# Hybrid transformer layer with attention, short convolution, gated linear attention and MLP

A Trainium2 kernel in raw Bass, and a series of changes to it. Each change is traced through the code, then its result is given.

The kernel runs four engine streams side by side through the weight phases BR, GT, WO, UP and DN, each a loop over trips of `n` weight panels. The sync engine loads panels into four slots of `raw`, ScalarE rounds each into `hi`, VectorE writes the remainder into `lo`, and TensorE multiplies both against the split activations into PSUM. The `Phase` class computes each threshold on `landed`, `hi_ready`, `lo_ready` and `panel_used` as an expression that is linear in the trip `i`, with constants fixed by the panel `q`. VectorE orders its own dependent instructions through the semaphore `vec`: `link` counts an increment in `chain`, and `linked(i)` waits for `i * chain[1] + (chain[0] + chain[2])`. PSUM sets 0 and 1 are handed back to TensorE through `set_free`.

## The inputs

The reference program's inputs, by name, type and shape:

~~~text
x: float32 [1, 256, 2048]
meta_tokens: float32 [16, 2048]
norm1_g: float32 [1, 2048]
w_in: float32 [1, 2048, 15384]
fox_b_f: float32 [1, 8]
gate_b: float32 [1, 6144]
conv_w: float32 [1, 3, 1024]
gla_w_g2: float32 [1, 16, 512]
gla_b_g: float32 [1, 512]
gla_norm_g: float32 [1, 1024]
w_a_o: float32 [1, 1024, 2048]
w_b_o: float32 [1, 1024, 2048]
w_c_o: float32 [1, 1024, 2048]
w_o: float32 [1, 2048, 2048]
norm2_g: float32 [1, 2048]
w_up: float32 [1, 2048, 11264]
mlp_conv_w: float32 [1, 3, 11264]
w_down: float32 [1, 5632, 2048]
final_norm_g: float32 [2048]
~~~

## The kernel

This version passes the check below. Parts that the changes do not touch are left out, as marked.

~~~python
from contextlib import ExitStack
import concourse.bass as bass
from concourse import mybir
ALU = mybir.AluOpType
ACT = mybir.ActivationFunctionType
F32 = mybir.dt.float32
F32R = mybir.dt.float32r
AX_X = mybir.AxisListType.X
P = 128
EPS = 1e-6
NEG = -1e30
SLOTS = 4
LOOK = 3
KJ = 4
COLS = 256
YP = 4
class Phase:
    def __init__(self, prev, trips, segments):
        self.trips, self.n = trips, sum(segments)
        self.base = prev.base + prev.trips * prev.n if prev else SLOTS
        self.land0 = [prev.land0[s] + prev.trips * prev.uses[s] for s in range(SLOTS)] if prev else [0] * SLOTS
        last = min(segments[-1], prev.segments[-1]) if prev else SLOTS
        self.segments = segments
        self.place = [(m, s) for m, length in enumerate(segments) for s in range(length)]
        self.back = [last if m == 0 else segments[m - 1] for m, _ in self.place]
        self.uses = [1 + sum(1 for length in segments if length > s) for s in range(SLOTS)]
    def wrap(self, i, q):
        return (i, q) if q < self.n else (i + 1, q - self.n)
    def slot(self, q):
        return self.place[q % self.n][1]
    def panel(self, i, q):
        return i * self.n + (self.base + q)
    def before(self, i, q):
        return self.panel(i, q) - self.back[q % self.n] + 1
    def landed(self, i, q):
        i, q = self.wrap(i, q)
        m, s = self.place[q]
        loads = 1 + sum(1 for length in self.segments[:m + 1] if length > s)
        return (i * self.uses[s]) * 16 + 16 * (self.land0[s] + loads)
def hybrid_layer(nc, x, meta_tokens, norm1_g, w_in, fox_b_f, gate_b, conv_w, gla_w_g2, gla_b_g,
                 gla_norm_g, w_a_o, w_b_o, w_c_o, w_o, norm2_g, w_up, mlp_conv_w, w_down,
                 final_norm_g, out):
    _, SEQ, D = x.shape
    META = meta_tokens.shape[0]
    T = META + SEQ
    KT = D // P
    FH = fox_b_f.shape[1]
    CONV_K, CH = conv_w.shape[1:]
    FW = w_a_o.shape[1]
    RANK, GK = gla_w_g2.shape[1:]
    GH = GK // P
    GV = w_c_o.shape[1]
    DFF = w_down.shape[1]
    FT = DFF // P
    BKT = FW // P
    Q0 = META - (CONV_K - 1)
    NQ = T - Q0
    QM = META - Q0
    C0 = Q0 - (CONV_K - 1)
    NC = T - C0
    SB = 8
    LEVELS = (64, 32, 16, 8)
    LV = len(LEVELS)
    NA, NB = 3 * P + META, 4 * P
    NSB = T // SB
    DV = GV // GH
    assert META == 2 * SB and SEQ == 2 * P and FW == CH == GV == 8 * P and DV == 2 * P and CONV_K == 3
    FOX_Q = 0
    FOX_K = FOX_Q + FW
    FOX_V = FOX_K + FW
    FOX_F = FOX_V + FW
    SC_B = FOX_F + FH
    SC_C = SC_B + CH
    SC_H = SC_C + CH
    GLA_Q = SC_H + CH
    GLA_K = GLA_Q + GK
    GLA_V = GLA_K + GK
    GLA_R = GLA_V + GV
    GLA_LR = GLA_R + GV
    GATES = GLA_LR + RANK
    SM_LR, SM_N = 32, 48
    BR = Phase(None, GH, [4] * 9)
    GT = Phase(BR, D // COLS, [4, 4, 4, 3, 3])
    WO = Phase(GT, D // COLS // 2, [4, 4])
    UP = Phase(WO, DFF // COLS, [4, 4])
    DN = Phase(UP, D // COLS // 2, [4, 4, 3, 4, 4, 3])
    BR_SET, BR_PER = (1, 1), (4, 4)
    GT_SET = tuple(BR_SET[s] + BR.trips * BR_PER[s] for s in range(2))
    WO_SET = tuple(GT_SET[s] + GT.trips * 3 for s in range(2))
    UP_SET = tuple(WO_SET[s] + WO.trips for s in range(2))
    DN_SET = tuple(UP_SET[s] + UP.trips for s in range(2))
    with ExitStack() as ctx:
        def sem(name):
            return ctx.enter_context(nc.semaphore(name))
        keep = ExitStack()
        def sb(name, shape, dt=F32, scope=None):
            return (scope or keep).enter_context(nc.sbuf_tensor(name, shape, dt))
        ps = ctx.enter_context(nc.psum_tensor("ps", [P, 8, 512], F32))
        AUX = [ps[:, 4 + b, :] for b in range(4)]
        def pset(s, n):
            return ps[:, 4:7:2, 0:n] if s == 2 else ps[:, 2 * s:2 * s + 2, 0:n]
# ... lines 102 to 109 left out
        NPAR = BG + GH
# ... lines 111 to 179 left out
        NTRI = NSB * (SB * (SB + 1) // 2)
# ... lines 181 to 260 left out
        def panel(buf, s):
            return buf[:, s, :].rearrange("p (j n) -> p j n", j=KJ)
        def tiles(buf, s, j, n):
            return buf[:, s, j * COLS + n * P:j * COLS + (n + 1) * P]
        tri_at = [NSB * sum(SB - u for u in range(r)) for r in range(SB)]
        def tri_r(r):
            return tri[:, tri_at[r]:tri_at[r] + NSB * (SB - r)].rearrange("p (i t) -> p i t", i=NSB)
        def subs(row):
            return row.rearrange("p (i t) -> p i t", t=SB)
        def chunks(row):
            return row[:, META:T].rearrange("p (c t) -> p c t", c=2)
        wi = w_in[0]
        block = ctx.enter_context(nc.Block())
        @block.sync
        def _(sp):
            sp.dma_start(prow[0:KT, 0, :], norm1_g[0].rearrange("(a b) -> a b", b=P)).then_inc(g1_in, 16)
            sp.dma_start(xa[:], meta_tokens).then_inc(g1_in, 16)
            for c in range(4):
                cols = slice(c * KJ * P, (c + 1) * KJ * P)
                sp.dma_start(xb[:, :, cols], x[0, :, cols].rearrange("(b p) n -> p b n", p=P)).then_inc(x_in[c], 16)
            sp.wait_ge(narrow_zero, 1)
            nwk = nw[:, 0:KT * SM_N].rearrange("p (k n) -> p k n", n=SM_N)
            sp.dma_start(nwk[:, :, 0:FH], wi[:, FOX_F:FOX_F + FH].rearrange("(k p) n -> p k n", p=P)).then_inc(narrow_in, 16)
            sp.dma_start(nwk[:, :, SM_LR:SM_LR + RANK],
                         wi[:, GLA_LR:GLA_LR + RANK].rearrange("(k p) n -> p k n", p=P)).then_inc(narrow_in, 16)
            sp.dma_start(wg2[:], gla_w_g2[0]).then_inc(small_in, 16)
            sp.dma_start(bf[:], fox_b_f[0].rearrange("(a b) -> a b", b=1)).then_inc(small_in, 16)
            for at, src, rows in ((N2, norm2_g[0], KT), (NF, final_norm_g, KT),
                                  (GB, gate_b[0], 3 * KT), (GN, gla_norm_g[0], 8), (BG, gla_b_g[0], GH)):
                sp.dma_start(prow[at:at + rows, 0, :], src.rearrange("(a b) -> a b", b=P)).then_inc(par_in, 16)
            sp.dma_start(prow[0:CONV_K * CH // P, 1, :], conv_w[0].rearrange("k (a b) -> (k a) b", b=P)).then_inc(par_in, 16)
            for k in range(CONV_K):
                sp.dma_start(prow[0:2 * FT, 2 + k, :], mlp_conv_w[0, k].rearrange("(a b) -> a b", b=P)).then_inc(par_in, 16)
            def load(ph, i, q, w, k0, col):
                sp.wait_ge(lo_ready, ph.before(i, q))
                if k0 == 0:
                    sp.sem_inc(sp_turn, 1)
                s = ph.slot(q)
                parts = 2 if q < SLOTS else 1
                kts = KJ // parts
                for j in range(0, KJ, kts):
                    sp.dma_start(panel(raw, s)[:, j:j + kts, :],
                                 w[(k0 + j) * P:(k0 + j + kts) * P, bass.ds(col, COLS)].rearrange("(j p) n -> p j n", p=P)
                                 ).then_inc(landed[s], 16)
            with sp.Fori(0, BR.trips) as i:
                for q in range(4):
                    sp.wait_ge(lo_ready, BR.before(i, q))
                    s = BR.slot(q)
                    for n, col in enumerate((GLA_Q, GLA_K)):
                        sp.dma_start(panel(raw, s)[:, :, n * P:(n + 1) * P],
                                     wi[q * KJ * P:(q + 1) * KJ * P, bass.ds(i * P + col, P)]
                                     .rearrange("(j p) n -> p j n", p=P)).then_inc(landed[s], 16)
                for p_, col in enumerate((GLA_V, FOX_V, FOX_K, FOX_Q, GLA_R, SC_C, SC_H, SC_B)):
                    for q in range(4):
                        load(BR, i, 4 * (p_ + 1) + q, wi, q * KJ, i * COLS + col)
            with sp.Fori(0, GT.trips) as i:
                for g in range(3):
                    for q in range(4):
                        load(GT, i, 4 * g + q, wi, q * KJ, i * COLS + (GATES + g * D))
                for g, w in enumerate((w_a_o, w_b_o, w_c_o)):
                    for q in range(2):
                        load(GT, i, 12 + 2 * g + q, w[0], q * KJ, i * COLS)
            with sp.Fori(0, WO.trips) as i:
                for q in range(8):
                    load(WO, i, q, w_o[0], (q % 4) * KJ, i * (2 * COLS) + (q // 4) * COLS)
            with sp.Fori(0, UP.trips) as i:
                for q in range(8):
                    load(UP, i, q, w_up[0], (q % 4) * KJ, i * COLS + (q // 4) * DFF)
            with sp.Fori(0, DN.trips) as i:
                for q in range(22):
                    load(DN, i, q, w_down[0], (q % 11) * KJ, i * (2 * COLS) + (q // 11) * COLS)
            for h in range(YP):
                for b in range(2):
                    sp.wait_ge(y_scaled, 2 * h + b + 1)
                    sp.dma_start(out[0, b * P:(b + 1) * P, h * (D // YP):(h + 1) * (D // YP)],
                                 ybuf[:, b, h * (D // YP):(h + 1) * (D // YP)]).then_inc(y_out, 16)
            sp.wait_ge(y_out, 2 * YP * 16)
        @block.gpsimd
        def _(pool):
# ... lines 340 to 360 left out
            def blocks(row, c, width):
                return row.rearrange("p (c i t) -> p c i t", c=c, t=width)
# ... lines 363 to 379 left out
        def _(act):
            def round_panel(ph, i, q):
                s = ph.slot(q)
                act.wait_ge(landed[s], ph.landed(i, q))
                act.wait_ge(panel_used, ph.before(i, q))
                nc.scalar.copy(hi[:, s, :], raw[:, s, :]).then_inc(hi_ready, 1)
            def pair_done(ph, i, q):
                act.wait_ge(panel_used, ph.panel(i, q) + 1)
# ... lines 388 to 391 left out
            def square_input(pair):
                act.wait_ge(xt_copied, pair + 1)
                if pair in (3, 4, 5):
                    act.wait_ge(xsq_sum, pair - 2)
                buf = 0 if pair == 0 else 1 + pair % 2 if pair < 6 else pair - 3
                nc.scalar.activation(sq1[:, buf], hT[:, 2 * pair:2 * pair + 2, :], ACT.Square).then_inc(xt_squared, 1)
            def round_input(pair):
                for kt in (2 * pair, 2 * pair + 1):
                    ins = nc.scalar.activation(xh[:, kt, :], hT[:, kt, :], ACT.Copy, scale=g1[:, kt:kt + 1])
                ins.then_inc(xg_hi, 1)
            for pair in range(KT // 2 - 1):
                square_input(pair)
                if pair == KT // 2 - 2:
                    square_input(pair + 1)
                round_input(pair)
                if pair == 3:
                    act.wait_ge(narrow_in, 32)
                    nc.scalar.copy(nw_h[:], nw[:]).then_inc(narrow_hi, 1)
            round_input(KT // 2 - 1)
            for q in range(LOOK):
                round_panel(BR, 0, q)
            act.wait_ge(par_t, 1)
            nc.scalar.copy(par[:, N2:], ps[:, 2, N2:NPAR])
            nc.scalar.copy(cvw[:].rearrange("p k a -> p (k a)"), ps[:, 2, P:P + CONV_K * CH // P])
            nc.scalar.copy(mcw[:].rearrange("p k a -> p (k a)"), ps[:, 3, 0:CONV_K * 2 * FT]).then_inc(set_free[1], 1)
            act.wait_ge(stat_inv, 1)
            nc.scalar.activation(rstd[:], rinv[:], ACT.Sqrt).then_inc(stat_root, 1)
            act.wait_ge(f_scaled, 1)
            act.wait_ge(small_in, 32)
            nc.scalar.activation(flog, fsc, ACT.Abs, bias=bf[:, 0:1]).then_inc(f_abs, 1)
            act.wait_ge(f_abs, 1)
            nc.scalar.activation(flog, flog, ACT.Exp, scale=-1.0).then_inc(z_exp, 1)
            for n, (g0, g1_) in enumerate(((0, 1), (1, GH))):
                act.wait_ge(z_min, g1_)
                for g in range(g0, g1_):
                    ins = nc.scalar.activation(lall[:, g, :], AUX[g][:, 0:T], ACT.Abs, bias=par[:, BG + g:BG + g + 1])
                ins.then_inc(z_abs, 1)
                act.wait_ge(z_abs, n + 1)
                nc.scalar.activation(lall[:, g0:g1_, :], lall[:, g0:g1_, :], ACT.Exp, scale=-1.0).then_inc(z_exp, 1)
            act.wait_ge(z_exp, 2)
            nc.scalar.activation(lall[:, 0:1, :], lall[:, 0:1, :], ACT.Ln, bias=ones[:, 0:1]).then_inc(z_log, 1)
            nc.scalar.activation(flog, flog, ACT.Ln, bias=ones[0:FH, 0:1]).then_inc(f_log, 1)
            act.wait_ge(z_exp, 3)
            nc.scalar.activation(lall[:, 1:GH, :], lall[:, 1:GH, :], ACT.Ln, bias=ones[:, 0:1]).then_inc(z_log, 1)
            with act.Fori(0, BR.trips) as i:
                for q in range(BR.n):
                    round_panel(BR, i, q + LOOK)
                    if q == 0:
                        act.wait_ge(b_ready, i + 1)
                        nc.scalar.activation(bh[:], ball[:, bass.ds(i, 1), :].rearrange("p a t -> p (a t)"),
                                             ACT.Copy, scale=1.0 / 16).then_inc(bh_ready, 1)
                        act.wait_ge(bh_ready, i + 1)
                        nc.scalar.activation(eb[:], bh[:], ACT.Exp).then_inc(eb_ready, 1)
                    if q == 3:
                        act.wait_ge(tri_sub, i + 1)
                        nc.scalar.activation(tri[:], tri[:], ACT.Exp).then_inc(tri_exp, 1)
                    if q == 4:
                        act.wait_ge(off_sub, i + 1)
                        nc.scalar.activation(ql[:, :, META:T], ql[:, :, META:T], ACT.Abs)
                        nc.scalar.activation(ql[:, LV - 1, 0:META], ql[:, LV - 1, 0:META], ACT.Abs).then_inc(off_abs, 1)
                        nc.scalar.activation(kd[:], kd[:], ACT.Exp, scale=-1.0)
                        act.wait_ge(off_abs, i + 1)
                        nc.scalar.activation(ql[:, :, META:T], ql[:, :, META:T], ACT.Exp, scale=-1.0)
                        nc.scalar.activation(ql[:, LV - 1, 0:META], ql[:, LV - 1, 0:META], ACT.Exp, scale=-1.0).then_inc(off_exp, 1)
                    if q == 8:
                        act.wait_ge(kd_ps, i + 1)
                        nc.scalar.copy(kdtok0[:], AUX[0][0:META, 0:P])
                        nc.scalar.copy(kdtok[:], AUX[0][:, P:2 * P]).then_inc(kdtok_ready, 1)
                    if q == 11:
                        act.wait_ge(gv_ps, i + 1)
                        nc.scalar.copy(gvt[:].rearrange("p c v -> p (c v)"), AUX[2][:, 0:2 * DV])
                        nc.scalar.copy(gvt0[:], AUX[3][0:META, 0:DV]).then_inc(gvt_ready, 1)
                    if q == 13:
                        act.wait_ge(st0_ps, i + 1)
                        nc.scalar.copy(state[:, 0, :], AUX[3][:, 0:DV]).then_inc(st0_ready, 1)
                    if q == 15:
                        act.wait_ge(go_ps, i + 1)
                        nc.scalar.activation(osq[:], ps[:, 5:8:2, Q0:T], ACT.Square)
# ... lines 470 to 504 left out
                    if q == 30:
                        act.wait_ge(pv_ps, i * 2 + 2)
                        nc.scalar.copy(bo_h[:, 0, bass.ds(i * 2, 2), :], ps[:, 5:8:2, Q0:T]).then_inc(oa_hi, 1)
                    if q == BR.n - 1:
                        act.wait_ge(ob_full, i + 1)
                        nc.scalar.copy(bo_h[:, 1, bass.ds(i * 2, 2), :], cy).then_inc(ob_hi, 1)
            nc.scalar.activation(warm[:], ones[:, 0:1], ACT.Sigmoid)
            with act.Fori(0, GT.trips) as i:
                for q in range(GT.n):
                    round_panel(GT, i, q + LOOK)
# ... lines 515 to 521 left out
                    if q == GT.n - 1:
                        act.wait_ge(mix_full, i + 1)
                        nc.scalar.copy(mix_h[:, bass.ds(i * 2, 2), :], mixf[:]).then_inc(mix_hi, 1)
            with act.Fori(0, WO.trips) as i:
                for q in range(WO.n):
                    round_panel(WO, i, q + LOOK)
# ... lines 528 to 536 left out
            def up_trip(i, first):
                for q in range(UP.n):
                    round_panel(UP, i, q + LOOK)
                    if first and q == 1:
                        act.wait_ge(r2_inv, 1)
                        nc.scalar.activation(rstd[:, 0:NQ], rinv[:, 0:NQ], ACT.Sqrt).then_inc(r2_root, 1)
                    if q == 5:
                        act.wait_ge(gate_conv, i + 1)
                        nc.scalar.activation(yg[:], yg[:], ACT.Silu).then_inc(gate_silu, 1)
                    if q == UP.n - 1:
                        act.wait_ge(act_full, i + 1)
                        nc.scalar.copy(act_h[:, bass.ds(i * 2, 2), :], yu[:]).then_inc(act_hi, 1)
            up_trip(0, True)
            with act.Fori(1, UP.trips) as i:
                up_trip(i, False)
            def down_trip(i, last):
                for q in range(DN.n):
# ... lines 554 to 557 left out
                    if q % 11 == 10:
# ... lines 559 to 564 left out
                        ins.then_inc(h3_scaled, 1)
            with act.Fori(0, DN.trips - 1) as i:
                down_trip(i, False)
            down_trip(DN.trips - 1, True)
# ... lines 569 to 571 left out
        def _(dve):
            chain = [0, 0, 0]
            def link(ins):
                chain[2] += 1
                ins.then_inc(vec, 1)
            def linked(i):
                dve.wait_ge(vec, i * chain[1] + (chain[0] + chain[2]))
            def trip(per):
                chain[1], chain[2] = per, 0
            def trips_done(trips):
                assert chain[1] == chain[2], chain
                chain[0] += trips * chain[1]
                chain[1] = chain[2] = 0
            def straight_done():
                chain[0] += chain[2]
                chain[2] = 0
            def split_panel(ph, i, q):
                s = ph.slot(q)
                dve.wait_ge(hi_ready, ph.panel(i, q) + 1)
                nc.vector.tensor_tensor(lo[:, s, :], raw[:, s, :], hi[:, s, :].bitcast(F32),
                                        ALU.subtract).then_inc(lo_ready, 1)
            def pair_done(ph, i, q):
                dve.wait_ge(panel_used, ph.panel(i, q) + 1)
            def root_step(i, n):
                link(nc.vector.tensor_tensor(newt[:, 0:n], rstd[:, 0:n], rstd[:, 0:n], ALU.mult))
                linked(i)
                link(nc.vector.scalar_tensor_tensor(out=newt[:, 0:n], in0=newt[:, 0:n], scalar=-0.5, in1=var[:, 0:n],
                                                    op0=ALU.mult, op1=ALU.mult))
                linked(i)
                link(nc.vector.scalar_tensor_tensor(out=rstd[:, 0:n], in0=newt[:, 0:n], scalar=1.5, in1=rstd[:, 0:n],
                                                    op0=ALU.add, op1=ALU.mult))
                linked(i)
            def evacuate(dst, ph, i, q, st, n, a=0):
                pair_done(ph, i, q)
                r = rs1[:, a:a + n].unsqueeze(1).broadcast_to([P, 2, n])
                nc.vector.tensor_tensor(dst, pset(st, n), r, ALU.mult).then_inc(set_free[st], 1)
# ... lines 608 to 610 left out
            def split_input(pair):
                dve.wait_ge(xg_hi, pair + 1)
                for kt in (2 * pair, 2 * pair + 1):
                    ins = nc.vector.scalar_tensor_tensor(out=xl[:, kt, :], in0=hT[:, kt, :], scalar=g1[:, kt:kt + 1],
                                                         in1=xh[:, kt, :].bitcast(F32), op0=ALU.mult, op1=ALU.subtract)
                ins.then_inc(xg_lo, 1)
# ... lines 617 to 627 left out
            split_input(7)
            split_panel(BR, 0, 0)
            dve.wait_ge(stat_ps, 1)
            link(nc.vector.tensor_scalar(var[:], ps[:, 1, 0:T], 1.0 / D, EPS, ALU.mult, ALU.add))
# ... lines 632 to 642 left out
            nc.vector.tensor_tensor(fsc, ps[0:FH, 0, 0:T], rs1[0:FH, :], ALU.mult).then_inc(f_scaled, 1)
            nc.vector.tensor_tensor(glr, ps[SM_LR:SM_LR + RANK, 0, 0:T], rs1[SM_LR:SM_LR + RANK, :],
                                    ALU.mult).then_inc(set_free[0], 1)
            dve.wait_ge(small_in, 32)
            dve.wait_ge(f_scaled, 1)
            link(nc.vector.tensor_scalar(fmin, fsc, bf[:, 0:1], 0.0, ALU.add, ALU.min))
            dve.wait_ge(set_free[1], 1)
            for g in range(GH):
                dve.wait_ge(z_ps, g + 1)
                nc.vector.tensor_scalar(zall[:, g, :], AUX[g][:, 0:T], par[:, BG + g:BG + g + 1], 0.0, ALU.add, ALU.min).then_inc(z_min, 1)
            split_panel(BR, 0, 1)
            nc.vector.memset(psum_row[:], 1.0)
            nc.vector.memset(gqk[:, 0, 0:Q0], 0.0)
            link(nc.vector.memset(every[:], 0.0))
            linked(0)
            link(nc.vector.memset(subs(every[:])[:, :, 0:1], 1.0))
            split_panel(BR, 0, 2)
            def sum_gates(g):
                for a, b in ((0, META), (META, META + P), (META + P, T)):
                    ins = nc.vector.tensor_tensor_scan(ball[:, g, a:b], zall[:, g, a:b], lall[:, g, a:b], 0.0, ALU.add, ALU.subtract)
                ins.then_inc(b_ready, 1)
            dve.wait_ge(z_min, GH)
            dve.wait_ge(z_log, 1)
            sum_gates(0)
            dve.wait_ge(f_log, 1)
            nc.vector.tensor_tensor_scan(crow[:], fmin, flog, 0.0, ALU.add, ALU.subtract).then_inc(c_ready, 1)
            dve.wait_ge(z_log, 2)
            for g in range(1, GH):
                sum_gates(g)
            dve.wait_ge(c_ready, 1)
            dve.wait_ge(mask_step, 21)
            dve.wait_ge(b_ready, GH)
            straight_done()
            with dve.Fori(0, BR.trips) as i:
                trip(27)
                for q in range(BR.n):
                    split_panel(BR, i, q + LOOK)
                    bs, q16, k16 = subs(bh[:]), subs(gqk[:, 0, :]), subs(gqk[:, 1, :])
                    if q == 0:
                        dve.wait_ge(bh_ready, i + 1)
                    if q == 14:
                        dve.wait_ge(st1_ready, i + 1)
                        link(nc.vector.memset(cst[:].bitcast(F32), 0.0))
                        for h in range(2):
                            ins = nc.vector.tensor_scalar(cneg[:, h, :], crow[:], ident[0:FH, bass.ds(i * 2 + h, 1)], -1.0,
                                                          ALU.mult, ALU.mult)
                        link(ins)
                        linked(i)
                        link(nc.vector.tensor_copy(cst[0:FH], cneg[:]))
                        linked(i)
                        nc.vector.tensor_tensor(cst[32:32 + FH], cneg[:], cst[0:FH].bitcast(F32), ALU.subtract).then_inc(cneg_ready, 1)
                    if q < 3:
                        for r in ((0, 1), (2, 3, 4), (5, 6, 7))[q]:
                            ins = nc.vector.tensor_tensor(tri_r(r), bs[:, :, r:SB], bs[:, :, r:r + 1].broadcast_to([P, NSB, SB - r]),
                                                          ALU.subtract)
                        if q == 2:
                            ins.then_inc(tri_sub, 1)
                    if q == 3:
                        for n, level in enumerate(LEVELS):
                            a = 0 if level == META // 2 else META
                            own = bh[:, a:T].rearrange("p (i t) -> p i t", t=2 * level)
                            nc.vector.tensor_tensor(ql[:, n, a:T].rearrange("p (i t) -> p i t", t=2 * level), own,
                                                    own[:, :, level - 1:level].broadcast_to([P, (T - a) // (2 * level), 2 * level]),
                                                    ALU.subtract)
                        nc.vector.tensor_scalar(kd[:, 0:META], bh[:, 0:META], bh[:, META - 1:META], None, ALU.subtract)
                        nc.vector.tensor_scalar(kd[:, META:META + P], bh[:, META:META + P], bh[:, META + P - 1:META + P], None,
                                                ALU.subtract).then_inc(off_sub, 1)
# ... lines 710 to 775 left out
                    if q in (21, 22):
                        h = q - 21
                        S = AUX[1 + 2 * h]
# ... lines 779 to 827 left out
                        for k in range(CONV_K):
                            for n in range(2):
                                tap = cvw[:, k, bass.ds(i * 2 + n, 1)]
                                if k == 0:
                                    ins = nc.vector.tensor_scalar(cy[:, n, :], cc[:, n, 0:NQ], tap, None, ALU.mult)
                                else:
                                    ins = nc.vector.scalar_tensor_tensor(out=cy[:, n, :], in0=cc[:, n, k:k + NQ], scalar=tap,
                                                                         in1=cy[:, n, :], op0=ALU.mult, op1=ALU.add)
                            link(ins)
                            linked(i)
                    if q == 34:
                        link(nc.vector.tensor_tensor(cy, cy, rs1[:, Q0:T].unsqueeze(1).broadcast_to([P, 2, NQ]), ALU.mult))
                        linked(i)
                    if q == 3:
                        pair_done(BR, i, q)
                        nc.vector.tensor_tensor(gqk[:, 1, :], ps[:, 1, 0:T], rs1[:], ALU.mult)
                        nc.vector.scalar_tensor_tensor(out=gqk[:, 0, Q0:T], in0=ps[:, 0, Q0:T], scalar=float(P) ** -0.5, in1=rs1[:, Q0:T],
                                                       op0=ALU.mult, op1=ALU.mult).then_inc(set_free[0], 1)
                    if q == 19:
                        pair_done(BR, i, q)
                        nc.vector.scalar_tensor_tensor(out=fq[:, :, Q0:T], in0=pset(0, NQ), scalar=float(P) ** -0.5,
                                                       in1=rs1[:, Q0:T].unsqueeze(1).broadcast_to([P, 2, NQ]),
                                                       op0=ALU.mult, op1=ALU.mult).then_inc(set_free[0], 1)
                    if q in (7, 11, 15, 23, 27, 31):
                        dst, a, n = {7: (gv[:], 0, T), 11: (fv[:], 0, T), 15: (fk[:], 0, T), 23: (gr, Q0, NQ),
                                     27: (cc, C0, NC), 31: (ch, C0, NC)}[q]
                        evacuate(dst, BR, i, q, (q // 4) % 2, n, a)
                    if q == BR.n - 1:
                        pair_done(BR, i, q)
                        nc.vector.tensor_tensor(cy, cy, pset(2, NQ), ALU.mult).then_inc(ob_full, 1)
                        dve.wait_ge(ob_hi, i + 1)
                        nc.vector.tensor_tensor(bo_l[:, 1, bass.ds(i * 2, 2), :], cy,
                                                bo_h[:, 1, bass.ds(i * 2, 2), :].bitcast(F32), ALU.subtract).then_inc(bo_lo, 1)
                trips_done(BR.trips)
            with dve.Fori(0, GT.trips) as i:
                trip(1)
                for q in range(GT.n):
                    split_panel(GT, i, q + LOOK)
                    if q in (3, 7, 11):
                        g = q // 4
                        evacuate(gate[:, g], GT, i, q, g % 2, NQ, Q0)
                    if q == 13:
                        dve.wait_ge(gate_ready, i * 3 + 1)
                        pair_done(GT, i, q)
                        nc.vector.tensor_tensor(mixf[:], pset(1, NQ), gate[:, 0], ALU.mult).then_inc(set_free[1], 1)
                    if q == 15:
                        dve.wait_ge(gate_ready, i * 3 + 2)
                        dve.wait_ge(set_free[1], i * 3 + (GT_SET[1] + 2))
                        pair_done(GT, i, q)
                        nc.vector.tensor_tensor(mixt[:], pset(0, NQ), gate[:, 1], ALU.mult).then_inc(set_free[0], 1)
                        dve.wait_ge(gate_ready, i * 3 + 3)
                        dve.wait_ge(set_free[0], i * 3 + (GT_SET[0] + 3))
                        link(nc.vector.tensor_tensor(mixf[:], mixf[:], mixt[:], ALU.add))
                        linked(i)
                    if q == 17:
                        pair_done(GT, i, q)
                        nc.vector.tensor_tensor(mixt[:], pset(1, NQ), gate[:, 2], ALU.mult).then_inc(set_free[1], 1)
                        dve.wait_ge(set_free[1], i * 3 + (GT_SET[1] + 3))
                        nc.vector.tensor_tensor(mixf[:], mixf[:], mixt[:], ALU.add).then_inc(mix_full, 1)
                        dve.wait_ge(mix_hi, i + 1)
                        nc.vector.tensor_tensor(mix_l[:, bass.ds(i * 2, 2), :], mixf[:],
                                                mix_h[:, bass.ds(i * 2, 2), :].bitcast(F32), ALU.subtract).then_inc(mix_lo, 1)
                trips_done(GT.trips)
            link(nc.vector.memset(sqsum[:], 0.0))
            linked(0)
            straight_done()
            with dve.Fori(0, WO.trips) as i:
                for q in range(WO.n):
                    split_panel(WO, i, q + LOOK)
# ... lines 897 to 957 left out
            up_trip(0, True)
            with dve.Fori(1, UP.trips) as i:
                up_trip(i, False)
            trips_done(UP.trips)
            link(nc.vector.memset(sqsum[:], 0.0))
            linked(0)
            straight_done()
            def copy_rows(pair, i, count):
                dve.wait_ge(yt_ps, count)
                nc.vector.tensor_copy(ybuf[:, :, bass.ds(i * (2 * COLS) + pair * COLS, COLS)],
                                      AUX[pair].rearrange("p (b n) -> p b n", b=2)).then_inc(yt_copied, 1)
# ... lines 969 to 992 left out
            down_trip(0, True, False)
            with dve.Fori(1, DN.trips - 1) as i:
                down_trip(i, False, False)
            trips_done(DN.trips - 1)
            down_trip(DN.trips - 1, False, True)
            trips_done(1)
            dve.wait_ge(fst_ps, 1)
            link(nc.vector.tensor_scalar(tokst[:, 0, :], ps[:, 6:8, 0], 1.0 / D, EPS, ALU.mult, ALU.add))
# ... lines 1001 to 1020 left out
        def _(pe):
# ... lines 1022 to 1034 left out
            def x_window(kt0, a, n):
                return lambda j: (xh[:, kt0 + j, a:a + n], xl[:, kt0 + j, a:a + n])
            pe.sem_inc(panel_used, SLOTS)
            def use_narrow(c):
                pe.wait_ge(xg_lo, 2 * (c + 1))
                pe.wait_ge(narrow_lo, 1)
                for kt in range(KJ * c, KJ * (c + 1)):
                    cols = slice(kt * SM_N, kt * SM_N + P)
                    nc.tensor.matmul(ps[:, 0, 0:T], nw_h[:, cols], xh[:, kt, :], start=kt == 0, stop=False)
                    nc.tensor.matmul(ps[:, 0, 0:T], nw_h[:, cols], xl[:, kt, :], start=False, stop=False)
                    ins = nc.tensor.matmul(ps[:, 0, 0:T], nw_l[:, cols], xh[:, kt, :], start=False, stop=kt == KT - 1)
                if c == 3:
                    ins.then_inc(narrow_ps, 1)
            pe.wait_ge(const_set, 3)
            def keep_warm(n, bank):
                for _ in range(n):
                    nc.tensor.matmul(ps[:, bank, 0:P], ident[:], ident[:], start=True, stop=True)
# ... lines 1052 to 1138 left out
            def fox_scores(i):
# ... lines 1140 to 1143 left out
                for h in range(2):
                    S = AUX[1 + 2 * h]
                    for at, q_at, keys in ((0, META + P, T), (T, META, META + P)):
                        nc.tensor.matmul(S[:, at:at + keys], fq[:, h, q_at:q_at + P], fk[:, h, 0:keys], start=True, stop=False)
                        nc.tensor.matmul(S[:, at:at + keys], ones_r[:], cst[:, h, 0:keys], start=False, stop=True)
                    at = T + META + P
                    nc.tensor.matmul(S[:, at:at + META], ones_r[:], cst[:, h, 0:META], start=True, stop=False)
                    nc.tensor.matmul(S[:, at:at + META], fq[:, h, Q0:Q0 + P], fk[:, h, 0:META], start=False,
                                     stop=True).then_inc(score_ps, 1)
                for c in range(2):
                    nc.tensor.transpose(AUX[2][:, c * FH:(c + 1) * FH], crow[:, META + c * P:META + (c + 1) * P],
                                        ident[0:FH, 0:FH])
                nc.tensor.transpose(AUX[2][0:QM, 2 * FH:3 * FH], crow[:, Q0:META], ident[0:FH, 0:FH]).then_inc(ctok_ps, 1)
            def fox_transposes(i, h):
                pe.wait_ge(p_ready, i * 2 + (h + 1))
                if h == 0:
                    pe.wait_ge(ctok_copied, i + 1)
                else:
                    pe.wait_ge(pt_copied, i * 2 + 1)
                t1 = T
                nc.tensor.transpose(AUX[0][:, 0:P], sc[:, h, META + P:T], ident[:])
                nc.tensor.transpose(AUX[0][:, P:2 * P], sc[:, h, META:META + P], ident[:])
                nc.tensor.transpose(AUX[0][:, 2 * P:3 * P], sc[:, h, t1 + META:t1 + META + P], ident[:])
                nc.tensor.transpose(AUX[2][0:META, 0:P], sc[:, h, 0:META], ident[:])
                nc.tensor.transpose(AUX[2][0:META, P:2 * P], sc[:, h, t1:t1 + META], ident[:])
                nc.tensor.transpose(AUX[2][0:META, 2 * P:2 * P + QM], sc[0:QM, h, t1 + META + P:t1 + 2 * META + P],
                                    ident[0:QM, 0:QM]).then_inc(pt_ps, 1)
            def fox_output(i, h):
                pe.wait_ge(pt_copied, i * 2 + (h + 1))
                o = AUX[1 + 2 * h]
                nc.tensor.matmul(o[:, META + P:T], vtok[:, 1, h, :], pt[:, 0:P], start=True, stop=False)
                nc.tensor.matmul(o[:, META + P:T], vtok[:, 0, h, :], pt[:, P:2 * P], start=False, stop=False)
                nc.tensor.matmul(o[:, META + P:T], vtok0[:, h, :], pt0[:, 0:P], start=False, stop=True)
                nc.tensor.matmul(o[:, META:META + P], vtok[:, 0, h, :], pt[:, 2 * P:3 * P], start=True, stop=False)
                nc.tensor.matmul(o[:, META:META + P], vtok0[:, h, :], pt0[:, P:2 * P], start=False, stop=True)
                nc.tensor.matmul(o[:, Q0:META], vtok0[:, h, :], pt0[:, 2 * P:2 * P + QM], start=True, stop=True).then_inc(pv_ps, 1)
            window = [(0, T)] * 4 + [(Q0, NQ), (Q0, NQ), (C0, NC), (C0, NC), (Q0, NQ)]
            with pe.Fori(0, BR.trips) as i:
                for q in range(BR.n):
                    pair = q // 4
                    st = pair % 2 if pair < 8 else 2
                    if q % 4 == 0 and pair < 8:
                        pe.wait_ge(set_free[st], i * BR_PER[st] + (BR_SET[st] + pair // 2))
                    if q == 32:
                        pe.wait_ge(oa_lo, i + 1)
                    a, n = window[pair]
                    use_panel(BR, i, q, st, x_window((q % 4) * KJ, a, n), n, q % 4 == 0, q % 4 == 3, 0 if pair else Q0)
                    gla_state_parts(i, q)
                    if q == 14:
                        gla_output(i)
                    if q == 17:
                        pe.wait_ge(gsq_sum, i + 1)
                        nc.tensor.matmul(AUX[0][:, 0:NQ], ones[:], osq[:, 0, :], start=True, stop=True).then_inc(gstat_ps, 1)
                    if q == 16:
                        pe.wait_ge(go_copied, i + 1)
                        pe.wait_ge(set_free[0], i * BR_PER[0] + (BR_SET[0] + 2))
                        for h in range(2):
                            for c in range(2):
                                nc.tensor.transpose(AUX[2][:, (2 * c + h) * P:(2 * c + h + 1) * P],
                                                    fv[:, h, META + c * P:META + (c + 1) * P], ident[:])
                            ins = nc.tensor.transpose(AUX[1][0:META, h * P:(h + 1) * P], fv[:, h, 0:META], ident[:])
                        ins.then_inc(vt_ps, 1)
                    if q == 20:
                        fox_scores(i)
                    if q == 25:
                        fox_transposes(i, 0)
                    if q == 27:
                        fox_transposes(i, 1)
                        fox_output(i, 0)
                    if q == 29:
                        fox_output(i, 1)
            with pe.Fori(0, GT.trips) as i:
                for q in range(GT.n):
                    if q < 12:
# ... lines 1218 to 1228 left out
                    if q == 12:
                        pe.wait_ge(bo_lo, BR.trips)
                    use_panel(GT, i, q, st, mv, NQ, kq == 0, kq == last)
            with pe.Fori(0, WO.trips) as i:
                for q in range(WO.n):
                    st, kq = q // 4, q % 4
# ... lines 1235 to 1239 left out
            def up_trip(i, first):
                for q in range(UP.n):
                    st, kq = q // 4, q % 4
                    if kq == 0:
                        pe.wait_ge(set_free[st], i + UP_SET[st])
                    if first:
                        pe.wait_ge(h2_lo, 2 * kq + 2)
                    use_panel(UP, i, q, st, x_window(kq * KJ, 0, NQ), NQ, kq == 0, kq == 3)
                    if first and q == 1:
                        pe.wait_ge(h2sq_sum, KT)
                        nc.tensor.matmul(AUX[0][:, 0:NQ], ones[:], sqsum[:, 0:NQ], start=True, stop=True).then_inc(r2_ps, 1)
            up_trip(0, True)
            with pe.Fori(1, UP.trips) as i:
                up_trip(i, False)
            def transpose_rows(pair, count):
                pe.wait_ge(h3_scaled, count)
                if not isinstance(count, int) or count > 1:
                    pe.wait_ge(yt_copied, count - 1)
                for b in range(2):
                    for n in range(2):
                        ins = nc.tensor.transpose(AUX[pair][:, b * COLS + n * P:b * COLS + (n + 1) * P],
                                                  hg[:, n, b * P:(b + 1) * P], ident[:])
                ins.then_inc(yt_ps, 1)
# ... lines 1263 to 1279 left out
            down_trip(0, True)
            with pe.Fori(1, DN.trips - 1) as i:
                down_trip(i, False)
            down_trip(DN.trips - 1, False, True)
# ... lines 1284 to 1289 left out
_INS = ['x', 'meta_tokens', 'norm1_g', 'w_in', 'fox_b_f', 'gate_b', 'conv_w', 'gla_w_g2', 'gla_b_g', 'gla_norm_g',
        'w_a_o', 'w_b_o', 'w_c_o', 'w_o', 'norm2_g', 'w_up', 'mlp_conv_w', 'w_down', 'final_norm_g']
def kernel(**inputs):
    import numpy as _np
    import concourse.bacc as _bacc
    from concourse import mybir as _mybir
    from concourse.bass_utils import run_bass_kernel_spmd as _run
    nc = _bacc.Bacc("TRN2", target_bir_lowering=False, num_devices=1)
    arrays, args = {}, []
    for name in _INS:
        a = _np.ascontiguousarray(inputs[name])
        arrays[f"in_{name}_dram"] = a
        args.append(nc.dram_tensor(f"in_{name}_dram", a.shape, _mybir.dt.from_np(a.dtype), kind="ExternalInput").ap())
    args.append(nc.dram_tensor("out_dram", inputs['x'].shape, F32, kind="ExternalOutput").ap())
# ... lines 1304 to 1307 left out
~~~

## The check

Each version is built for the chip and then run in the instruction-level simulator with its race detector on. The run must end, and the outputs must be finite and agree with the reference within bounds. A version can fail by a data race (a PSUM bank conflict among them), a semaphore race, a deadlock, NaN or inf, wrong values, a read of memory that it has not written, or a refusal by the build. The simulator fills memory that was never written with NaN and refuses most reads of bytes that still belong to an earlier tile.

## Change 1, to the kernel above

~~~diff
--- before.py
+++ after.py
@@ -302,7 +302,7 @@
                     sp.dma_start(panel(raw, s)[:, j:j + kts, :],
                                  w[(k0 + j) * P:(k0 + j + kts) * P, bass.ds(col, COLS)].rearrange("(j p) n -> p j n", p=P)
                                  ).then_inc(landed[s], 16)
-            with sp.Fori(0, BR.trips) as i:
+            for i in range(BR.trips):
                 for q in range(4):
                     sp.wait_ge(lo_ready, BR.before(i, q))
                     s = BR.slot(q)
@@ -433,7 +433,7 @@
             nc.scalar.activation(flog, flog, ACT.Ln, bias=ones[0:FH, 0:1]).then_inc(f_log, 1)
             act.wait_ge(z_exp, 3)
             nc.scalar.activation(lall[:, 1:GH, :], lall[:, 1:GH, :], ACT.Ln, bias=ones[:, 0:1]).then_inc(z_log, 1)
-            with act.Fori(0, BR.trips) as i:
+            for i in range(BR.trips):
                 for q in range(BR.n):
                     round_panel(BR, i, q + LOOK)
                     if q == 0:
@@ -858,7 +858,7 @@
                         dve.wait_ge(ob_hi, i + 1)
                         nc.vector.tensor_tensor(bo_l[:, 1, bass.ds(i * 2, 2), :], cy,
                                                 bo_h[:, 1, bass.ds(i * 2, 2), :].bitcast(F32), ALU.subtract).then_inc(bo_lo, 1)
-                trips_done(BR.trips)
+            trips_done(BR.trips)
             with dve.Fori(0, GT.trips) as i:
                 trip(1)
                 for q in range(GT.n):
@@ -1178,7 +1178,7 @@
                 nc.tensor.matmul(o[:, META:META + P], vtok0[:, h, :], pt0[:, P:2 * P], start=False, stop=True)
                 nc.tensor.matmul(o[:, Q0:META], vtok0[:, h, :], pt0[:, 2 * P:2 * P + QM], start=True, stop=True).then_inc(pv_ps, 1)
             window = [(0, T)] * 4 + [(Q0, NQ), (Q0, NQ), (C0, NC), (C0, NC), (Q0, NQ)]
-            with pe.Fori(0, BR.trips) as i:
+            for i in range(BR.trips):
                 for q in range(BR.n):
                     pair = q // 4
                     st = pair % 2 if pair < 8 else 2
~~~

The change writes the four-trip BR loop out in Python for the sync, ScalarE and TensorE streams, keeps it a device loop on VectorE, and dedents `trips_done(BR.trips)` out of that loop. Two things are to be checked: whether the thresholds on `landed`, `panel_used` and `set_free` from an integer `i` equal those from the loop register, and whether `trips_done` still advances `chain[0]` by exactly `BR.trips` trips of links.

`ph.landed(i, q)` is `(i * self.uses[s]) * 16 + 16 * (self.land0[s] + loads)`. The assert fixes `GH`, and so `BR.trips`, at 4. Sync gives each slot ten increments of 16 a trip, two for the first panel and eight after it, and ScalarE's threshold steps by 160. `round_panel(BR, i, q + LOOK)` waits on `panel_used` for 36*i + q + 4. TensorE waits on `set_free[st]` for 4*i + 1 + `pair // 2`, and VectorE frees set 0 at q 3, 11, 19, 27 and set 1 at q 7, 15, 23, 31. `wrap` tests only `q`, so the integers 0 to 3 give the register's values.

VectorE's body is traced once. `trip(27)` leaves `chain` at [B, 27, 0], where B counts the links before the loop, and the body's 27 links make it [B, 27, 27]. No line stands between the body's end and the moved call, so its assert holds and it runs once. `chain[0]` becomes B + 108, the count to which four passes of 27 increments bring `vec`.

Verdict: it passes the check.

Result: the version passed the check.

## Change 2, on top of change 1

~~~diff
--- before.py
+++ after.py
@@ -673,7 +673,7 @@
             dve.wait_ge(mask_step, 21)
             dve.wait_ge(b_ready, GH)
             straight_done()
-            with dve.Fori(0, BR.trips) as i:
+            for i in range(BR.trips):
                 trip(27)
                 for q in range(BR.n):
                     split_panel(BR, i, q + LOOK)
@@ -858,7 +858,7 @@
                         dve.wait_ge(ob_hi, i + 1)
                         nc.vector.tensor_tensor(bo_l[:, 1, bass.ds(i * 2, 2), :], cy,
                                                 bo_h[:, 1, bass.ds(i * 2, 2), :].bitcast(F32), ALU.subtract).then_inc(bo_lo, 1)
-            trips_done(BR.trips)
+                trips_done(BR.trips)
             with dve.Fori(0, GT.trips) as i:
                 trip(1)
                 for q in range(GT.n):
~~~

The change turns VectorE's BR loop into a Python `for` and indents `trips_done(BR.trips)` into its body. Two things are to be checked: whether the thresholds that `linked(i)` puts on `vec` in each trip equal the number of links issued by then, and whether `split_panel` given an integer `i` waits on `hi_ready` for the panel that ScalarE has just rounded.

`link` adds one to `chain[2]` and one to `vec`, so `straight_done()` leaves `chain[0]` at B, the number of links issued on `vec` by then. In trip 0, after c links, `linked(0)` waits for B + c, which is exact. Then `trips_done(BR.trips)` finds 27 equal to 27 and adds 4 * 27 = 108 to `chain[0]`, though one trip of 27 links has run. In trip 1 `linked(1)` waits for 27 + (B + 108 + c), while the links issued number B + 27 + c. The threshold is 108 too high.

`split_panel(BR, i, q + LOOK)` waits on `hi_ready` for 36*i + q + 8, the same number that the register gives, and ScalarE adds one per panel. That place holds.

The links that could raise `vec` stand behind the wait in VectorE's own queue, which the Trainium skill's page "PSUM — Partial Sum Buffer" calls strict FIFO. VectorE stops, `lo_ready` stops rising, and sync parks in `sp.wait_ge(lo_ready, ph.before(i, q))`. No further load raises `landed[s]`, so ScalarE parks in `round_panel`. No stream can move.

Verdict: it deadlocks.

Result: the version deadlocked.

~~~text
DeadlockException: Deadlock detected!
simulate(): machine quiescent with 52 timeline(s) still parked — deadlock:
  core 0 I-11549: parked on SemWait { wait: SyncWait { sync_type: semaphore, id: 96, ant_name: Some("barrier_Pool_Activation_PE_DVE_SP_gather"), wait_mode: sem_ge_imm, wait_value: Some(4), wait_reg: None }, receive_overhead_ns: 8 }
  core 0 I-1336: parked on SemWait { wait: SyncWait { sync_type: semaphore, id: 101, ant_name: Some("landed1"), wait_mode: sem_ge_imm, wait_value: Some(240), wait_reg: None }, receive_overhead_ns: 4 }
  core 0 I-190: parked on SemWait { wait: SyncWait { sync_type: semaphore, id: 105, ant_name: Some("lo_ready"), wait_mode: sem_ge_imm, wait_value: Some(50), wait_reg: None }, receive_overhead_ns: 0 }
[cut]
~~~

## Change 3, on top of change 1

~~~diff
--- before.py
+++ after.py
@@ -673,7 +673,7 @@
             dve.wait_ge(mask_step, 21)
             dve.wait_ge(b_ready, GH)
             straight_done()
-            with dve.Fori(0, BR.trips) as i:
+            for i in range(BR.trips):
                 trip(27)
                 for q in range(BR.n):
                     split_panel(BR, i, q + LOOK)
~~~

The change turns VectorE's BR loop into a Python `for`, with `trips_done(BR.trips)` standing after it. Two things are to be checked: whether `trip(27)`, now executed once per trip, leaves `chain` such that `linked(i)` waits on `vec` for exactly the links issued so far, and whether `chain[0]` enters the GT loop at the true count of `vec`.

`trip(27)` sets `chain[1]` to 27 and `chain[2]` to 0 and does not touch `chain[0]`, which `straight_done()` left at B, the number of links issued before the loop. The body holds 27 links, as the assert in `trips_done` demands of the version it starts from. When trip i begins, `vec` is due to receive B + 27*i increments from earlier links. After c links of that trip, `linked(i)` waits for 27*i + (B + c), which is the number issued. This is exact for i = 0, 1, 2 and 3, because `chain[0]` stays at B through all four.

After the last trip `chain` is [B, 27, 27]. `trips_done(BR.trips)` stands outside the loop and runs once: 27 equals 27, and `chain[0]` becomes B + 4 * 27 = B + 108. The four trips issued 108 links, so `vec` reaches the same count. In the GT loop `trip(1)` follows, and at `q == 15` `linked(i)` waits for i + (B + 108 + 1), the links issued by that line of trip i.

Verdict: it passes the check.

Result: the version passed the check.

## Change 4, to the kernel above

~~~diff
--- before.py
+++ after.py
@@ -302,7 +302,7 @@
                     sp.dma_start(panel(raw, s)[:, j:j + kts, :],
                                  w[(k0 + j) * P:(k0 + j + kts) * P, bass.ds(col, COLS)].rearrange("(j p) n -> p j n", p=P)
                                  ).then_inc(landed[s], 16)
-            with sp.Fori(0, BR.trips) as i:
+            for i in range(BR.trips):
                 for q in range(4):
                     sp.wait_ge(lo_ready, BR.before(i, q))
                     s = BR.slot(q)
~~~

The change writes the sync engine's BR loop of weight loads out in Python, while the other engines keep their device loops. Two things are to be checked: whether every `dma_start` reads the same columns of `wi` into the same slot of `raw`, and whether the waits on `lo_ready` and the increments of `landed[s]` keep the counts that the looping engines expect.

`BR.slot(q)` is `q % 4` and holds no `i`, so every panel keeps its slot of `raw`. The assert fixes `GH`, and so `BR.trips`, at 4. The first four panels read `bass.ds(i * P + col, P)`, at offsets 0, 128, 256 and 384 from `GLA_Q` and `GLA_K`. The other panels pass `i * COLS + col` to `load`, at offsets 0, 256, 512 and 768. The rows come from `q * KJ * P`. The integers 0 to 3 give the register's addresses, in the same order.

`BR.before(i, q)` is 36*i + q + 1, and `split_panel` adds one to `lo_ready` per panel, 36 a trip. Each slot of `landed` gets two increments of 16 for its first panel and one for each of eight later panels, 160 a trip, which is the step `(i * self.uses[s]) * 16` in ScalarE's threshold. `sp_turn` rises where `k0 == 0`, eight times a trip and 32 times in the four trips. The GT phase then starts from `land0` 40, the 640 that four trips leave.

Verdict: it passes the check.

Result: the version passed the check.

## Change 5, to the kernel above

~~~diff
--- before.py
+++ after.py
@@ -1178,7 +1178,7 @@
                 nc.tensor.matmul(o[:, META:META + P], vtok0[:, h, :], pt0[:, P:2 * P], start=False, stop=True)
                 nc.tensor.matmul(o[:, Q0:META], vtok0[:, h, :], pt0[:, 2 * P:2 * P + QM], start=True, stop=True).then_inc(pv_ps, 1)
             window = [(0, T)] * 4 + [(Q0, NQ), (Q0, NQ), (C0, NC), (C0, NC), (Q0, NQ)]
-            with pe.Fori(0, BR.trips) as i:
+            for i in range(BR.trips):
                 for q in range(BR.n):
                     pair = q // 4
                     st = pair % 2 if pair < 8 else 2
~~~

The change writes TensorE's BR loop out in Python, while the other engines keep their device loops. Two things are to be checked: whether the waits on `set_free`, `p_ready` and `pt_copied` get the same thresholds from an integer `i` as from the register, and whether the matmuls and transposes keep their order, `start` flags and PSUM banks in every trip.

The wait on `set_free[st]` is `i * BR_PER[st] + (BR_SET[st] + pair // 2)`, that is 4*i + 1 + `pair // 2`. VectorE frees set 0 at q 3, 11, 19, 27 and set 1 at q 7, 15, 23, 31, four each a trip. `fox_transposes` waits on `p_ready` for `i * 2 + (h + 1)`, which is 1 and 2 in trip 0 and 7 and 8 in trip 3; `pt_copied` steps by two in the same way. All are linear in `i`, so the integers 0 to 3 give the register's values, and the streams that raise these semaphores are untouched.

Set, bank and flag arguments depend on `q` alone: `st` is `pair % 2` or 2, and `use_panel` gets `q % 4 == 0` and `q % 4 == 3`. Sets 0, 1 and 2 are banks 0 and 1, 2 and 3, 4 and 6. Four copies of the body stand in trip order, and the Trainium skill's page "TensorE: Matmul & The Clock Gate" states that matmuls start and complete in program order. Each accumulation therefore begins and ends as it did under the register.

Verdict: it passes the check.

Result: the version passed the check.

## Change 6, on top of change 3

~~~diff
--- before.py
+++ after.py
@@ -433,7 +433,7 @@
             nc.scalar.activation(flog, flog, ACT.Ln, bias=ones[0:FH, 0:1]).then_inc(f_log, 1)
             act.wait_ge(z_exp, 3)
             nc.scalar.activation(lall[:, 1:GH, :], lall[:, 1:GH, :], ACT.Ln, bias=ones[:, 0:1]).then_inc(z_log, 1)
-            for i in range(BR.trips):
+            with act.Fori(0, BR.trips) as i:
                 for q in range(BR.n):
                     round_panel(BR, i, q + LOOK)
                     if q == 0:
~~~

The change puts ScalarE's BR loop back into a device loop, while the sync, VectorE and TensorE streams keep theirs written out in Python. Two things are to be checked: whether `round_panel`, traced once, waits on `landed[s]` and `panel_used` for the right panel in each trip, and whether increments such as `hi_ready` and `bh_ready` reach the counts that the unrolled VectorE stream waits for.

`round_panel` takes its slot from `ph.slot(q)`, which holds no `i`, and `wrap` compares only `q` with `self.n`. Traced once with a register, `landed` gives 160*i + 16*(2 + m) for segment m, and `panel_used` is waited for at 36*i + q + 4. At q 33 to 35, `q + LOOK` is 36 to 38 and `wrap` returns `i + 1`. In trip 3 that makes 4 * 160 + 32 = 672, which equals the first GT panels' 16 * (40 + 2). Each trip so waits for its own panel.

The body runs four times. Each pass adds 36 to `hi_ready`, the step in VectorE's `ph.panel(i, q) + 1`. It adds one to `bh_ready`, for which VectorE waits at 1, 2, 3 and 4.

Overwriting `bh` in the next pass is ordered too: at `q == BR.n - 1` ScalarE waits for `ob_full` at `i + 1`. VectorE raises that in its own last panel, after the `tri_r` and `ql` subtractions of q 0 to 3 that read `bh`.

Verdict: it passes the check.

Result: the version passed the check.

## Change 7, to the kernel above

~~~diff
--- before.py
+++ after.py
@@ -673,7 +673,7 @@
             dve.wait_ge(mask_step, 21)
             dve.wait_ge(b_ready, GH)
             straight_done()
-            with dve.Fori(0, BR.trips) as i:
+            for i in range(BR.trips):
                 trip(27)
                 for q in range(BR.n):
                     split_panel(BR, i, q + LOOK)
~~~

The change turns VectorE's BR loop from a device loop into a Python `for` and leaves the rest of its body as printed. Two things are to be checked: whether an integer `i` gives `bass.ds` and the semaphore waits the same values as the register, and whether `chain[0]`, as `trips_done(BR.trips)` updates it, keeps each `linked(i)` threshold equal to the links issued on `vec`.

`split_panel(BR, i, q + LOOK)` waits on `hi_ready` for 36*i + q + 8, and `bass.ds(i * 2 + h, 1)` starts at 2*i + h. Both are linear in `i`, so the integers 0 to 3 give the register's values. That place holds.

`trips_done(BR.trips)` stands in the loop's body, which Python now runs four times. Let B be `chain[0]` and the links issued when the loop begins. Trip 0 waits for B + c after c links, which is exact. Its closing call finds 27 equal to 27 and adds 4 * 27 = 108, though 27 links have run. In trip 1 `linked(1)` waits for 27 + (B + 108 + c), while B + 27 + c links are issued, 108 short.

`vec` rises through `link` on VectorE, and the missing links stand behind this wait in a queue that the Trainium skill's page "PSUM — Partial Sum Buffer" calls strict FIFO. VectorE halts, `lo_ready` stops, sync parks before its next load, `landed[s]` stops, and ScalarE parks in `round_panel`.

Verdict: it deadlocks.

Result: the version deadlocked.

~~~text
DeadlockException: Deadlock detected!
simulate(): machine quiescent with 52 timeline(s) still parked — deadlock:
  core 0 I-1211: parked on SemWait { wait: SyncWait { sync_type: semaphore, id: 101, ant_name: Some("landed1"), wait_mode: sem_ge_reg, wait_value: None, wait_reg: Some("Activation_tmp_1202") }, receive_overhead_ns: 4 }
  core 0 I-2516: parked on SemWait { wait: SyncWait { sync_type: semaphore, id: 109, ant_name: Some("vec"), wait_mode: sem_ge_imm, wait_value: Some(143), wait_reg: None }, receive_overhead_ns: 7 }
  core 0 I-2517: parked on DeviceAcquire { device: Engine { engine: DVE, component: WAIT_STAGE }, role: OTHER, parts: DeviceParts { mask: 65535, mode: 0 } }
  core 0 I-2519: parked on DeviceAcquire { device: Engine { engine: DVE, component: WAIT_STAGE }, role: OTHER, parts: DeviceParts { mask: 65535, mode: 0 } }
[cut]
~~~
